# A change to a kernel

A Trainium2 kernel in Tile for eight cores. Each change is traced through the code before it is run; then its result is given, and at the end why.

## The inputs

From the reference program:

~~~python
D_MODEL = 2048
BATCH = 1
SEQ = 512
DEPTH = 1
HEAD_DIM = 64
N_Q_HEADS = 16
N_KV_HEADS = 2
Q_PER_KV = N_Q_HEADS // N_KV_HEADS
ATTN_WIDTH = N_Q_HEADS * HEAD_DIM
KV_WIDTH = N_KV_HEADS * HEAD_DIM
WINDOW = 128
BLOCK = 128
ROPE_THETA = 10000.0
CONV_WIDTH = D_MODEL - ATTN_WIDTH
CONV_GROUPS = CONV_WIDTH // HEAD_DIM
SHORT_CONV_K = 3
MIX_WIDTH = ATTN_WIDTH + CONV_WIDTH
IN_WIDTH = ATTN_WIDTH + 2 * KV_WIDTH + 3 * CONV_WIDTH
D_FF = 5632
FFN_CONV_K = 3
LN_EPS = 1e-5
DEEPNORM_ALPHA = (2 * DEPTH) ** 0.25
DEEPNORM_BETA = (8 * DEPTH) ** -0.25
NEG_INF = -1e30
kernel_name = "hymba_swa_sink_shortconv_convffn_deepnorm"
_drawn_inputs = setup_float32
def setup_float32(seed: int = 0) -> dict:
    key = jax.random.key(0)
    ks = jax.random.split(key, 12)
    f32 = jnp.float32
    x = jax.random.normal(ks[0], (BATCH, SEQ, D_MODEL), f32)
    w_in = jax.random.normal(ks[1], (DEPTH, D_MODEL, IN_WIDTH), f32) * D_MODEL ** -0.5
    attn_sinks = jax.random.normal(ks[2], (DEPTH, N_Q_HEADS), f32) * 0.5
    short_conv_w = jax.random.normal(ks[3], (DEPTH, SHORT_CONV_K, CONV_WIDTH), f32) * SHORT_CONV_K ** -0.5
    w_out = jax.random.normal(ks[4], (DEPTH, MIX_WIDTH, D_MODEL), f32) * (MIX_WIDTH ** -0.5 * DEEPNORM_BETA)
    ln1_g = 1.0 + 0.02 * jax.random.normal(ks[5], (DEPTH, D_MODEL), f32)
    ln1_b = 0.02 * jax.random.normal(ks[6], (DEPTH, D_MODEL), f32)
    ffn_w_up = jax.random.normal(ks[7], (DEPTH, D_MODEL, 2 * D_FF), f32) * D_MODEL ** -0.5
    ffn_conv_w = jax.random.normal(ks[8], (DEPTH, FFN_CONV_K, 2 * D_FF), f32) * FFN_CONV_K ** -0.5
    ffn_w_down = jax.random.normal(ks[9], (DEPTH, D_FF, D_MODEL), f32) * (D_FF ** -0.5 * DEEPNORM_BETA)
    ln2_g = 1.0 + 0.02 * jax.random.normal(ks[10], (DEPTH, D_MODEL), f32)
    ln2_b = 0.02 * jax.random.normal(ks[11], (DEPTH, D_MODEL), f32)
    return {"x": x, "w_in": w_in, "attn_sinks": attn_sinks, "short_conv_w": short_conv_w,
            "w_out": w_out, "ln1_g": ln1_g, "ln1_b": ln1_b, "ffn_w_up": ffn_w_up,
            "ffn_conv_w": ffn_conv_w, "ffn_w_down": ffn_w_down, "ln2_g": ln2_g, "ln2_b": ln2_b}
def setup_float32(seed=0):
    import zlib
    import numpy as np
    out = dict(_drawn_inputs(seed))
    spreads = {}
    factors = {'attn_sinks': 22.813, 'ln2_g': 8.208, 'ln2_b': 8.33}
    for name, (base, spread) in spreads.items():
        noise = np.random.default_rng([zlib.crc32(name.encode()), seed]).standard_normal(out[name].shape)
        drawn = base * np.exp(spread * noise) if base else spread * noise
        out[name] = __import__('jax').numpy.asarray(drawn.astype(out[name].dtype))
    for name, factor in factors.items():
        out[name] = (out[name] * factor).astype(out[name].dtype)
    return out
def setup_inputs():
    return {k: jnp.asarray(v).astype(jnp.bfloat16) for k, v in setup_float32(0).items()}
~~~

## The kernel

This version passes the check below.

~~~python
import numpy as np
import ml_dtypes
from concourse import bass, mybir
from concourse.replica_groups import get_hbm_peer
BF = mybir.dt.bfloat16
F32 = mybir.dt.float32
OP = mybir.AluOpType
AF = mybir.ActivationFunctionType
ALL = ("core_a", "core_b", "hbm")
OUT = ("hbm", "core_a", "core_b")
RS = (0, 2, 4, 6, 1, 3, 5, 7)
ALPHA = 2.0 ** 0.25
EPS = 1e-5
NEG = -1e30
H = 256
def input_shard_spec():
    return {
        "x": (None, None, "hbm"),
        "w_in": (None, "hbm", None),
        "w_out": (None, None, OUT),
        "ffn_w_down": (None, None, ALL),
        "short_conv_w": (None, None, ALL),
        "attn_sinks": (None, ALL),
    }
def _constants():
    mats = np.zeros((128, 4, 128), np.float32)
    mats[:, 0, :] = np.eye(128)
    for b in (0, 64):
        for i in range(32):
            mats[b + 32 + i, 1, b + i] = -1.0
            mats[b + i, 1, b + 32 + i] = 1.0
    for i in range(64):
        mats[i, 2, i] = 1.0
        mats[i, 2, 64 + i] = 1.0
    for b in (0, 64):
        for i in range(32):
            mats[32 + i, 3, b + i] = -1.0
            mats[i, 3, b + 32 + i] = 1.0
    inv = 10000.0 ** (-np.arange(32, dtype=np.float64) / 32)
    ang = np.arange(512, dtype=np.float64)[None, :] * inv[:, None]
    trig = np.stack([np.tile(np.cos(ang), (4, 1)), np.tile(np.sin(ang), (4, 1))], 1)
    return mats.astype(ml_dtypes.bfloat16), trig.astype(np.float32).astype(ml_dtypes.bfloat16)
def kernel(tc, ins, outs):
    nc = tc.nc
    PE, V, A, G, SP = nc.tensor, nc.vector, nc.scalar, nc.gpsimd, nc.sync
    x, w_in, w_up, w_dn = ins["x"], ins["w_in"], ins["ffn_w_up"], ins["ffn_w_down"]
    cw = ins["ffn_conv_w"]
    out = outs[0]
    mats_np, trig_np = _constants()
    mats_d = nc.inline_tensor(mats_np, name="c_mats")
    trig_d = nc.inline_tensor(trig_np, name="c_trig")
    from contextlib import ExitStack
    with ExitStack() as es:
        pp = es.enter_context(tc.sbuf_pool(name="pp", bufs=1))
        wp = es.enter_context(tc.sbuf_pool(name="wp", bufs=1))
        tp = es.enter_context(tc.sbuf_pool(name="tp", bufs=2))
        ps = es.enter_context(tc.psum_pool(name="ps", bufs=8))
        KB = 1024
        def bank(shape, dt, name):
            return ps.tile(shape, dt, tag="b", name=name)
        xin = wp.tile([128, 4, 1024], BF, name="xin", offset=0)
        xT = wp.tile([128, 8, 512], BF, name="xT", offset=16 * KB)
        rb = [wp.tile([128, H], BF, name=f"rb{i}", offset=24 * KB + 512 * i) for i in range(9)]
        sb = [wp.tile([128, H], BF, name=f"sb{i}", offset=(15 * KB + 512, 15 * KB)[i] if i < 2 else 24 * KB + 512 * (7 + i)) for i in range(9)]
        dgc = wp.tile([128, 3, 128], BF, name="dgc", offset=12 * KB)
        wi = [wp.tile([128, 8, 256], BF, name=f"wi{i}", offset=(32 + 4 * i) * KB) for i in range(5)]
        HW = H + 2
        hR = [[wp.tile([128, 8, HW], BF, name=f"hR{h}{j}", offset=52 * KB + (2 * h + j) * 4160) for j in range(2)] for h in range(2)]
        mR = [pp.tile([128, 8, H], BF, name=f"mR{i}") for i in range(4)]
        mRv = [[mR[h * 2 + p][:] for p in range(2)] for h in range(2)]
        sQ = [pp.tile([128, 8, 2], F32, name=f"sQ{i}") for i in range(4)]
        aR = [[pp.tile([128, 8, H], BF, name=f"aR{h}{j}") for j in range(5)] for h in range(2)]
        aHt = pp.tile([128, 8, H], BF, name="aHt")
        aH = [aHt[64 * h : 64 * h + 64, :, :] for h in range(2)]
        aHc = [pp.tile([128, 4, H], BF, name=f"aHc{h}") for h in range(2)]
        sR = [pp.tile([128, 8, 4], F32, name=f"sR{h}") for h in range(2)]
        recv = [m for m in mR] + [t for r in hR for t in r] + [t for r in aR for t in r] + [aHt] + sR + sQ + rb
        mats = pp.tile([128, 3, 128], BF, name="mats")
        identt = pp.tile([128, 128], BF, name="identt")
        trig = pp.tile([128, 2, 512], BF, name="trig")
        mask = pp.tile([128, 2, 256], BF, name="mask")
        wo = pp.tile([128, 16, 256], BF, name="wo")
        wuA = [pp.tile([128, 16, 256], BF, name=f"wuA{s}") for s in range(2)]
        KB0 = 9
        wuB0 = pp.tile([128, KB0, 960], BF, name="wuB0")
        xoT = pp.tile([128, 2, 512], BF, name="xoT")
        xoG = pp.tile([128, 2, 512], BF, name="xoG")
        vrows = pp.tile([64, 128], BF, name="vrows")
        vw = pp.tile([6, 2, 3, 128], BF, name="vw")
        vec = pp.tile([128, 72], F32, name="vec")
        gown = pp.tile([128, 2], F32, name="gown")
        gdn = pp.tile([128, 4], F32, name="gdn")
        sink = pp.tile([128, 2], F32, name="sink")
        sinkb = pp.tile([128, 2], BF, name="sinkb")
        kr = pp.tile([128, 640], BF, name="kr")
        vtok = pp.tile([128, 4, 64], BF, name="vtok")
        chs = pp.tile([128, 514], BF, name="chs")
        ones = pp.tile([128, 128], BF, name="ones")
        mhalf = pp.tile([128, 2], F32, name="mhalf")
        epst = pp.tile([128, 1], F32, name="epst")
        stc = pp.tile([128, 11, 2], F32, name="stc")
        kvR = aHt
        kvs = pp.tile([128, 256], BF, name="kvs")
        ident = identt[:]
        es.enter_context(tc.manual_schedule(engines={mybir.EngineType.PE, mybir.EngineType.Pool, mybir.EngineType.SP, mybir.EngineType.DVE, mybir.EngineType.Activation}))
        def after(d, e):
            tc.add_manual_dep(d.ins, e.ins.name, mybir.DependencyInfo(mybir.DependencyClass.Sync, mybir.DependencyReason.DATA), reason="pace")
        paced = []
        def pace(o, i):
            d = SP.dma_start(out=o, in_=i)
            if len(paced) >= 2:
                after(d, paced[-2])
            paced.append(d)
            return d
        V.memset(ones[:], 1.0)
        V.memset(vrows[32:64, :], 0.0)
        V.memset(vw[:], 0.0)
        G.memset(identt[:], 1.0)
        G.affine_select(out=identt[:], in_=identt[:], pattern=[[1, 128]], compare_op=OP.is_equal, fill=0.0, base=0, channel_multiplier=-1)
        def load_x(h, f0, f1):
            SP.dma_start(out=xin[:, 2 * h : 2 * h + 2, f0:f1], in_=x[0, h * H : (h + 1) * H, f0:f1].rearrange("(b p) f -> p b f", p=128))
        def load_wi(i, c0, k0, k1, fn):
            fn(wi[i][:, k0:k1, :], w_in[0, k0 * 128 : k1 * 128, c0].rearrange("(k p) f -> p k f", p=128))
        def plain(o, i):
            SP.dma_start(out=o, in_=i)
        for h in range(2):
            load_x(h, 0, 512)
            load_x(h, 512, 1024)
        pid = SP.partition_id()
        def cw_rows(t):
            SP.dma_start(out=vw[0:5, :, t, :], in_=cw3[t, :, bass.ds(pid * 704, 640)].rearrange("s (c f) -> c s f", c=5))
        def unit(c0):
            return bass.ds((pid // 2) * 256 + c0, 256)
        cw3 = cw[0, :, :].rearrange("t (s f) -> t s f", s=2)
        load_wi(1, unit(0), 0, 4, plain)
        load_wi(1, unit(0), 4, 8, plain)
        load_wi(0, slice(1024, 1280), 0, 8, plain)
        load_wi(2, unit(2304), 0, 8, plain)
        SP.dma_start(out=mats[:], in_=mats_d[:, 1:4, :])
        plain(trig[:], trig_d[:, :, :])
        load_wi(3, unit(3328), 0, 8, plain)
        SP.dma_start(out=sinkb[:], in_=ins["attn_sinks"][0, :].partition_broadcast(128))
        SP.dma_start(out=vrows[32:35, :], in_=ins["short_conv_w"][0, :, :])
        SP.dma_start(out=vrows[0:16, :], in_=ins["ln1_g"][0, :].rearrange("(k f) -> k f", f=128))
        SP.dma_start(out=vrows[16:32, :], in_=ins["ln1_b"][0, :].rearrange("(k f) -> k f", f=128))
        for t in range(3):
            cw_rows(t)
        SP.dma_start(out=vw[5:6, 0, :, :].rearrange("p t (s f) -> p (t s) f", s=2), in_=cw3[:, :, bass.ds(pid * 704 + 640, 64)].rearrange("t s f -> (t s) f"))
        def load_wuA(q, s):
            for e in (2 * q, 2 * q + 1):
                d = pace(wuA[s][:, e * 4 : e * 4 + 4, :], w_up[0, e * 512 : e * 512 + 512, bass.ds(pid * 704 + 5632 * s, 256)].rearrange("(k p) f -> p k f", p=128))
            return d
        def load_wuB(t, k0, ka, kb):
            for s in range(2):
                pace(t[:, ka - k0 : kb - k0, s * 512 : s * 512 + 448], w_up[0, ka * 128 : kb * 128, bass.ds(pid * 704 + 5632 * s + 256, 448)].rearrange("(k p) f -> p k f", p=128))
        V.memset(kvs[:, 192:256], 0.0)
        V.memset(epst[:], EPS)
        V.memset(mhalf[:], -0.5)
        V.memset(kr[:, 0:128], 0.0)
        V.memset(chs[:, 0:2], 0.0)
        G.memset(mask[:], 0.0)
        G.memset(mask[:, 0, 0:128], NEG)
        G.affine_select(out=mask[:], in_=mask[:], pattern=[[0, 2], [1, 256]], compare_op=OP.is_gt, fill=NEG, base=0, channel_multiplier=-1)
        G.affine_select(out=mask[:], in_=mask[:], pattern=[[0, 2], [-1, 256]], compare_op=OP.is_ge, fill=NEG, base=128, channel_multiplier=1)
        pidv = V.partition_id()
        pida = A.partition_id()
        dmy = pp.tile([128, 2], F32, name="dmy")
        A.activation(dmy[:], mhalf[:], AF.Exp)
        nsem = 1 + 4 + 6 + 12 + 8 + 6 + 9 + 1
        cc = es.enter_context(tc.collective(replica_groups=[list(range(8))], shared_outs=[t[:] for t in recv], sems=nsem))
        sem_i = [0]
        def gather(dst, src, acq):
            s = cc.sems[sem_i[0]]
            sem_i[0] += 1
            inc = cc.remote_dma_broadcast_einops(dst, src, remote_sem=s, repeat="R p f -> S p R f")
            cc.wait_inc(s, 16, acquire=[acq])
        def copy_to(eng, o, i):
            if eng is A:
                A.activation(o, i, AF.Copy)
            else:
                V.tensor_copy(o, i)
        nx = [0]
        lsem = cc.sems[nsem - 1]
        def send(t, n):
            i = nx[0]
            nx[0] += 1
            src, dst = sb[i][:, 0:n], rb[i][:, 0:n]
            A.activation(src.rearrange("p (o f) -> p o f", o=1), t[:, bass.ds(1 - pida % 2, 1), :], AF.Copy)
            sem = cc.sems[sem_i[0]]
            sem_i[0] += 1
            for arm in tc.SwitchCoreId([mybir.EngineType.Pool], n=128):
                peer = get_hbm_peer(arm.pa)
                cc.remote_dma(dst, src, remote_sem=sem, pid=peer.peer_pid, routing_id=arm.pa.rid, dma_engine_mask=peer.peer_dma_mask, local_sem=lsem)
            cc.wait_inc(sem, 16, acquire=[dst])
            return t, dst
        def merge(o, td):
            t, r = td
            V.tensor_tensor(o.rearrange("p (o f) -> p o f", o=1), t[:, bass.ds(pidv % 2, 1), :], r.rearrange("p (o f) -> p o f", o=1), op=OP.add)
        def trc(h, c):
            t = bank([128, 4, H], BF, f"xt{h}{c}")
            for kk in range(4):
                for b in range(2):
                    PE.transpose(t[:, kk, b * 128 : b * 128 + 128], xin[:, 2 * h + b, (4 * c + kk) * 128 : (4 * c + kk + 1) * 128], ident)
            for e, o in ((V, 0), (A, 2)):
                copy_to(e, xT[:, 4 * c + o : 4 * c + o + 2, h * H : (h + 1) * H], t[:, o : o + 2, :])
        def proj_sub(t, i, h, u):
            for k in range(8):
                PE.matmul(t[:, u, :], wi[i][:, k, u * 128 : u * 128 + 128], xT[:, k, h * H : (h + 1) * H], start=(k == 0), stop=(k == 7))
        def proj(i, h):
            t = bank([128, 2, H], F32, f"pj{i}{h}")
            for u in range(2):
                proj_sub(t, i, h, u)
            return t
        def cosv(h):
            return trig[:, 0, h * H : (h + 1) * H]
        def sinv(h):
            return trig[:, 1, h * H : (h + 1) * H]
        def kv_pre():
            wkv = wp.tile([128, 8, 256], BF, name="wkv", offset=8 * KB)
            xq = wp.tile([128, 8, 128], BF, name="xq", offset=13 * KB)
            V.tensor_copy(xq[:], xT[:, :, bass.ds((pidv // 2) * 128, 128)])
            for a in range(2):
                V.tensor_copy(wkv[:].rearrange("p k (g a c) -> p k g a c", a=2, g=2)[:, :, :, a, :], wi[0][:].rearrange("p k (a g c) -> p k g a c", a=2, g=2)[:, :, :, a, :])
            return wkv, xq
        def kv_proj(wx):
            t = bank([128, 2, 128], F32, "kvp")
            for g in range(2):
                for k in range(8):
                    PE.matmul(t[:, g, :], wx[0][:, k, g * 128 : g * 128 + 128], wx[1][:, k, :], start=(k == 0), stop=(k == 7))
            return t
        kvs_done = []
        def kv_send2(kvb):
            kd = bank([128, 2, 128], F32, "kd")
            PE.matmul(kd[:, 0, :], mats[:, 1, :], kvb[:], start=True, stop=True)
            PE.matmul(kd[:, 1, :], mats[:, 2, :], kvb[:], start=True, stop=True)
            vt = bank([128, 128], BF, "vt")
            PE.transpose(vt[:], kvb[:], ident)
            A.activation(kvs[:, 128:192], vt[:, 64:128], AF.Copy)
            v4 = pidv // 2
            t1 = tp.tile([128, 128], BF, tag="k1", bufs=1)
            t2 = tp.tile([128, 128], BF, tag="k2", bufs=1)
            V.tensor_tensor(t1[:], kd[:, 0, :], trig[:, 0, bass.ds(v4 * 128, 128)], op=OP.mult)
            V.tensor_tensor(t2[:], kd[:, 1, :], trig[:, 1, bass.ds(v4 * 128, 128)], op=OP.mult)
            kvs_done.append(V.tensor_tensor(kvs[:, 0:128], t1[:], t2[:], op=OP.add))
            gather(kvR[:], kvs[:], kvR[:])
        def kv_recv():
            kvg = kvR[:].rearrange("p (q g) f -> p q g f", g=2)
            V.tensor_scalar(kr[:, 128:640].rearrange("p (a o b) -> p a o b", a=4, o=1), kvg[:, :, bass.ds(pidv // 4, 1), 0:128], 0.125, None, op0=OP.mult)
            A.activation(vtok[:].rearrange("p q (o f) -> p q o f", o=1), kvg[:, :, bass.ds(pida // 4, 1), 128:192], AF.Copy)
        def q_post(h, qb):
            qd = bank([128, H], F32, f"qd{h}")
            PE.matmul(qd[:], mats[:, 0, :], qb[:], start=True, stop=True)
            t1 = tp.tile([128, H], BF, tag="t1")
            t2 = tp.tile([128, H], BF, tag="t2")
            qr = tp.tile([128, H], BF, tag="qr")
            V.tensor_tensor(t1[:], qb[:], cosv(h), op=OP.mult)
            V.tensor_tensor(t2[:], qd[:], sinv(h), op=OP.mult)
            V.tensor_tensor(qr[:], t1[:], t2[:], op=OP.add)
            return qr
        def scores(h, qr):
            sps = []
            for hd in range(2):
                sp = bank([128, 2, 256], F32, f"sp{h}{hd}")
                for b in range(2):
                    PE.matmul(sp[:, b, :], qr[hd * 64 : hd * 64 + 64, b * 128 : (b + 1) * 128],
                              kr[hd * 64 : hd * 64 + 64, (2 * h + b) * 128 : (2 * h + b) * 128 + 256], start=True, stop=True)
                sps.append(sp)
            return sps
        sm_t = {}
        def smx_a(h, hd, sp):
            if hd == 0:
                sm_t[h] = [wp.tile([128, 2, 2, 256], F32, name=f"ss{h}", offset=4 * KB * h),
                           wp.tile([128, 4, 256], BF, name=f"pu{h}", offset=(8 + 2 * h) * KB)]
                for tag in ("mx", "ng", "ek", "sm", "dn"):
                    w = tp.tile([128, 4], F32, tag=tag, name=tag)
                    sm_t[h].append(w)
            ss, pu, mx, ng, ek, sm, dn = sm_t[h]
            u = slice(2 * hd, 2 * hd + 2)
            for b in range(2):
                V.tensor_tensor_reduce(out=ss[:, hd, b, :], in0=sp[:, b, :], in1=mask[:, h + b if h == 0 else 1, :],
                                       scale=1.0, scalar=sink[:, hd : hd + 1], op0=OP.add, op1=OP.max,
                                       accum_out=mx[:, hd * 2 + b : hd * 2 + b + 1])
            V.tensor_scalar(ng[:, u], mx[:, u], -1.0, None, op0=OP.mult)
            for b in range(2):
                i = hd * 2 + b
                A.activation(pu[:, i, :], ss[:, hd, b, :], AF.Exp, bias=ng[:, i : i + 1], accum_out=sm[:, i : i + 1])
            A.activation(ek[:, u], ng[:, u], AF.Exp, bias=sink[:, hd : hd + 1])
        def smx_b(h, hd):
            ss, pu, mx, ng, ek, sm, dn = sm_t[h]
            u = slice(2 * hd, 2 * hd + 2)
            V.tensor_tensor(dn[:, u], sm[:, u], ek[:, u], op=OP.add)
            V.reciprocal(dn[:, u], dn[:, u])
            for b in range(2):
                i = hd * 2 + b
                V.tensor_scalar(pu[:, i, :], pu[:, i, :], dn[:, i : i + 1], None, op0=OP.mult)
        def ptr(h, pn):
            pT = wp.tile([128, 8, 128], BF, name=f"pT{h}", offset=(12 + 2 * h) * KB)
            t = bank([128, 8, 128], BF, f"pt{h}")
            for u in range(4):
                for kb in range(2):
                    PE.transpose(t[:, u * 2 + kb, :], pn[:, u, kb * 128 : (kb + 1) * 128], ident)
            V.tensor_copy(pT[:], t[:])
            return pT
        def pv(h, pT):
            o = bank([128, H], F32, f"pv{h}")
            for hd in range(2):
                for b in range(2):
                    kbs = [kb for kb in range(2) if 2 * h + b - 1 + kb >= 0]
                    for kb in kbs:
                        PE.matmul(o[hd * 64 : hd * 64 + 64, b * 128 : (b + 1) * 128], vtok[:, 2 * h + b - 1 + kb, :],
                                  pT[:, (hd * 2 + b) * 2 + kb, :], start=(kb == kbs[0]), stop=(kb == kbs[-1]))
            ma = tp.tile([128, H], BF, tag="ma")
            gates.append(A.activation(ma[:], o[:], AF.Copy))
            gather(mRv[h][0], ma[:], mR[2 * h][:])
        gates = []
        def conv_c(h, td):
            cb = tp.tile([128, H], BF, tag="cb")
            merge(cb[:], td)
            return cb
        def conv_h(h, td, cb):
            b0 = h * H
            hm = tp.tile([128, H], BF, tag="hm", bufs=1)
            merge(hm[:], td)
            V.tensor_tensor(chs[:, 2 + b0 : 2 + b0 + H], hm[:], cb[:], op=OP.mult)
        def conv_taps(h):
            b0 = h * H
            y = bank([128, H], F32, f"cv{h}")
            for i in range(3):
                PE.matmul(y[:], dgc[:, i, :], chs[:, i + b0 : i + b0 + H], start=(i == 0), stop=(i == 2))
            return y
        def conv_b(h, t, y3):
            mc = tp.tile([128, H], BF, tag="mc", bufs=2)
            bm = tp.tile([128, H], BF, tag="hm", bufs=1)
            merge(bm[:], t)
            gates.append(V.tensor_tensor(mc[:], bm[:], y3[:], op=OP.mult))
            gather(mRv[h][1], mc[:], mR[2 * h + 1][:])
        last_mm = [None]
        def op_mm(t, h, j, p):
            for i in range(8):
                last_mm[0] = PE.matmul(t[:], wo[:, p * 8 + i, j * 128 : (j + 1) * 128], mRv[h][p][:, i, :], start=(p == 1 and i == 0), stop=(p == 0 and i == 7))
        wm = bank([128, 128], F32, "warm")
        for i in range(22):
            PE.matmul(wm[:], ones[:], ones[:], start=True, stop=True)
        for h in range(2):
            trc(h, 0)
            trc(h, 1)
        wx = kv_pre()
        qA = send(proj(1, 0), H)
        qB = send(proj(1, 1), H)
        qbA = tp.tile([128, H], BF, tag="qb")
        merge(qbA[:], qA)
        kvt = send(kv_proj(wx), 128)
        qbB = tp.tile([128, H], BF, tag="qb")
        t = bank([128, 2, H], F32, "pj20")
        proj_sub(t, 2, 0, 0)
        kvb = tp.tile([128, 128], BF, tag="kvb", bufs=1)
        merge(kvb[:], kvt)
        merge(qbB[:], qB)
        V.tensor_copy(sink[:], sinkb[:])
        proj_sub(t, 2, 0, 1)
        cA = send(t, H)
        kv_send2(kvb)
        pace(wi[4][:], w_in[0, :, unit(1280)].rearrange("(k p) f -> p k f", p=128))
        after(paced[-1], kvs_done[0])
        for e in range(4):
            d = pace(wo[:, 8 - e // 2 * 8 + e % 2 * 4 : 12 - e // 2 * 8 + e % 2 * 4, :], ins["w_out"][0, (8 - e // 2 * 8 + e % 2 * 4) * 128 : (12 - e // 2 * 8 + e % 2 * 4) * 128, :].rearrange("(k p) f -> p k f", p=128))
        load_wuA(0, 0)
        load_wuA(1, 0)
        qrA = q_post(0, qbA)
        cB = send(proj(2, 1), H)
        cbA = conv_c(0, cA)
        qrB = q_post(1, qbB)
        vp = bank([128, 128], BF, "vp")
        for i in range(6):
            PE.transpose(vp[:, i * 6 : i * 6 + 6], vw[:, i % 2, i // 2, :], identt[0:6, 0:6])
        PE.transpose(vp[:, 64:128], vrows[:], identt[0:64, 0:64])
        V.tensor_copy(vec[:, 0:36], vp[:, 0:36])
        V.tensor_copy(vec[:, 36:71], vp[:, 64:99])
        for i in range(3):
            V.tensor_scalar(dgc[:, i, :], ident, vec[:, 68 + i : 69 + i], None, op0=OP.mult)
        hA = send(proj(3, 0), H)
        kv_recv()
        cbB = conv_c(1, cB)
        A.activation(xoT[:], xT[:, bass.ds((pida // 2) * 2, 2), :], AF.Copy, scale=ALPHA)
        t = proj(3, 1)
        spA = scores(0, qrA)
        hB = send(t, H)
        conv_h(0, hA, cbA)
        spB = scores(1, qrB)
        y3A = conv_taps(0)
        smx_a(0, 0, spA[0])
        smx_a(0, 1, spA[1])
        tbA = proj(4, 0)
        bA = send(tbA, H)
        smx_a(1, 0, spB[0])
        conv_h(1, hB, cbB)
        smx_a(1, 1, spB[1])
        y3B = conv_taps(1)
        tbB = proj(4, 1)
        bB = send(tbB, H)
        smx_b(0, 0)
        smx_b(0, 1)
        conv_b(0, bA, y3A)
        pTA = ptr(0, sm_t[0][1])
        smx_b(1, 0)
        smx_b(1, 1)
        pv(0, pTA)
        conv_b(1, bB, y3B)
        tA = [bank([128, H], F32, f"opA{j}") for j in range(2)]
        tB = [bank([128, H], F32, f"opB{j}") for j in range(2)]
        cc.wait_inc(lsem, 16 * nx[0], acquire_for_writing=[t[:] for t in sb], block_collective=True)
        op_mm(tA[0], 0, 0, 1)
        pTB = ptr(1, sm_t[1][1])
        op_mm(tA[1], 0, 1, 1)
        pv(1, pTB)
        for q in range(2):
            load_wuA(q, 1)
            if q == 0:
                after(paced[-2], gates[-1])
        A.activation(dmy[:], mhalf[:], AF.Silu)
        V.tensor_copy(gown[:, 0:2], vec[:, bass.ds((pidv % 2) * 8 + (pidv // 2) * 2 + 36, 2)])
        V.tensor_scalar(gdn[:, 0:2], vec[:, bass.ds(pidv * 2 + 36, 2)], -1.0, None, op0=OP.mult)
        V.tensor_copy(gdn[:, 2:4], vec[:, bass.ds(pidv * 2 + 52, 2)])
        for j in range(2):
            V.tensor_scalar(xoG[:, j, :], xoT[:, j, :], gown[:, j : j + 1], None, op0=OP.mult)
        for j in range(2):
            hx = hR[0][j][:].rearrange("p (m k) f -> p m k f", k=2)
            g4, b4 = (vec[:, o : o + 16].rearrange("p (k m j) -> p m k j", k=2, m=4)[:, :, :, j : j + 1] for o in (36, 52))
            V.tensor_scalar(hx[:, :, :, H : H + 1], g4, -1.0, None, op0=OP.mult)
            V.tensor_copy(hx[:, :, :, H + 1 : H + 2], b4)
        wd = wp.tile([128, 44, 256], BF, name="wd", offset=16 * KB)
        us = [wp.tile([128, 516], BF, name=f"us{c}", offset=16 * KB + 44 * 512 + c * 1056) for c in range(11)]
        x1o = wp.tile([128, 2, 512], BF, name="x1o", offset=50 * KB)
        for c in range(11):
            V.memset(us[c][:, 0:2], 0.0)
        def oproj(h, j, t):
            op_mm(t, h, j, 0)
            hg = tp.tile([128, H], BF, tag=("hg", "mc")[h], bufs=2)
            V.scalar_tensor_tensor(hg[:], t[:], gown[:, j : j + 1], xoG[:, j, h * H : (h + 1) * H], op0=OP.mult, op1=OP.add)
            gather(hR[h][j][:, :, 0:H], hg[:], hR[h][j][:])
            hb = tp.tile([128, H], BF, tag=f"hb{j}")
            V.tensor_tensor(hb[:], xoT[:, j, h * H : (h + 1) * H], t[:], op=OP.add)
            sq = tp.tile([128, H], BF, tag=f"sq{j}", bufs=1)
            A.activation(sq[:], hb[:], AF.Square)
            return hb, sq
        def stats(h, hs):
            t = bank([128, 4], F32, f"st{h}")
            for tb in range(2):
                for s in range(2):
                    for j in range(2):
                        PE.matmul(t[:, tb * 2 + s : tb * 2 + s + 1], hs[j][s][:, tb * 128 : (tb + 1) * 128], ones[:, 0:1], start=(j == 0), stop=(j == 1))
            sf = tp.tile([128, 4], F32, tag="sf")
            A.activation(sf[:], t[:], AF.Copy)
            gather(sR[h][:], sf[:], sR[h][:])
        def rstd_of(tot, n, tag):
            me = tp.tile([128, n, 2], F32, tag=tag + "me")
            V.tensor_scalar(me[:], tot, 1.0 / 2048, None, op0=OP.mult)
            m2 = tp.tile([128, n], F32, tag=tag + "m2")
            V.tensor_tensor(m2[:], me[:, :, 0], me[:, :, 0], op=OP.mult)
            va = tp.tile([128, n], F32, tag=tag + "va")
            V.scalar_tensor_tensor(va[:], me[:, :, 1], EPS, m2[:], op0=OP.add, op1=OP.subtract)
            rs = tp.tile([128, n], F32, tag=tag + "rs")
            G.tensor_tensor(rs[:], va[:], mhalf[:, 0:n], op=OP.pow)
            mr = tp.tile([128, n], F32, tag=tag + "mr")
            V.tensor_tensor(mr[:], me[:, :, 0], rs[:], op=OP.mult)
            return rs, mr
        def ln1_scale(h):
            tot = tp.tile([128, 2, 2], F32, tag="tot")
            V.tensor_reduce(tot[:].rearrange("p a b -> p (a b)"), sR[h][:].rearrange("p r c -> p c r"), axis=mybir.AxisListType.X, op=OP.add)
            rs, mr = rstd_of(tot[:], 2, "l1")
            dg = tp.tile([128, 4, 128], BF, tag="dg", bufs=1)
            for i, v in enumerate((rs, mr)):
                for tb in range(2):
                    V.tensor_scalar(dg[:, i * 2 + tb, :], ident, v[:, tb : tb + 1], None, op0=OP.mult)
            return dg
        def ln1_bc(h, dg):
            t = bank([128, 2, H], F32, f"bc{h}")
            for i in range(2):
                for tb in range(2):
                    PE.matmul(t[:, i, tb * 128 : (tb + 1) * 128], ones[:], dg[:, i * 2 + tb, :], start=True, stop=True)
            bc = tp.tile([128, 2, H], BF, tag="bc")
            V.tensor_copy(bc[:, 0, :], t[:, 0, :])
            A.activation(bc[:, 1, :], t[:, 1, :], AF.Copy)
            return bc
        def own_x1(h, bc, hs):
            for j in range(2):
                w = x1o[:, j, h * H : (h + 1) * H]
                m = tp.tile([128, H], BF, tag=f"sq{j}", bufs=1)
                V.tensor_scalar(m[:], bc[:, 1, :], gdn[:, j : j + 1], gdn[:, 2 + j : 3 + j], op0=OP.mult, op1=OP.add)
                wv = w.rearrange("p (o f) -> p o f", o=1)
                V.tensor_tensor(wv, hR[h][j][:, bass.ds((pidv % 4) * 2 + pidv // 4, 1), 0:H], bc[:, 0:1, :], op=OP.mult)
                V.tensor_tensor(w, w, m[:], op=OP.add)
        KO = [(r, j) for j in range(2) for r in RS]
        def wslice(c, k):
            s, j = divmod(c, 5)
            if c < 10 and j < 2:
                return wuA[s][:, k, j * 128 : j * 128 + 128]
            t, kk = (wuB0, k) if k < KB0 else (wuB1, k - KB0)
            o = 384 if c == 10 else s * 512 + (j - 2) * 128
            return t[:, kk, o : o + 128]
        def up_mm(c, h):
            n = HW if h == 0 else H
            t = bank([128, HW], F32, f"up{h}{c}")
            for i, (r, j) in enumerate(KO):
                PE.matmul(t[:, 0:n], wslice(c, (r % 2) * 8 + r // 2 * 2 + j), hR[h][j][:, r, 0:n], start=(i == 0), stop=(i == 15))
            return t
        def cvec(c, tap):
            i = tap * 12 + (5 if c == 10 else c if c < 5 else c + 1)
            return vec[:, i : i + 1]
        pend = []
        va_of = {}
        def flush_a():
            if pend:
                c, h, v0 = pend[0]
                b0 = h * H
                v1 = tp.tile([128, H], BF, tag="y2", bufs=3)
                V.scalar_tensor_tensor(v1[:], us[c][:, 1 + b0 : 1 + b0 + H], cvec(c, 1), v0[:], op0=OP.mult, op1=OP.add)
                pend[0] = (c, h, v1)
        def flush_b():
            if not pend:
                return
            c, h, v1 = pend.pop()
            b0 = h * H
            v2 = tp.tile([128, H], BF, tag="y1", bufs=3)
            V.scalar_tensor_tensor(v2[:], us[c][:, b0 : b0 + H], cvec(c, 0), v1[:], op0=OP.mult, op1=OP.add)
            sa = tp.tile([128, H], BF, tag="qb")
            if c < 5:
                A.activation(sa[:], v2[:], AF.Silu)
                va_of[h] = sa
            elif c < 10:
                at = tp.tile([128, H], BF, tag="ma")
                V.tensor_tensor(at[:], va_of[h][:], v2[:], op=OP.mult)
                gather(aR[h][c - 5][:], at[:], aR[h][c - 5][:])
            else:
                A.activation(sa[64:128, :], v2[0:64, :], AF.Silu)
                att = tp.tile([128, H], BF, tag="mc", bufs=2)
                at = att[64 * h : 64 * h + 64, :]
                V.tensor_tensor(at, sa[64:128, :], v2[64:128, :], op=OP.mult)
                gather(aH[h], at, aH[h])
        def conv_u(c, h, t, bc):
            b0 = h * H
            if h == 0:
                V.tensor_copy(stc[:, c, :], t[:, H : H + 2])
            z = tp.tile([128, H], BF, tag="t1")
            m = tp.tile([128, H], BF, tag="t2")
            v0 = tp.tile([128, H], BF, tag="qr")
            u = us[c][:, 2 + b0 : 2 + b0 + H]
            A.activation(m[:], bc[:, 1, :], AF.Identity, scale=stc[:, c, 0:1], bias=stc[:, c, 1:2])
            V.tensor_tensor(z[:], t[:, 0:H], bc[:, 0, :], op=OP.mult)
            flush_a()
            V.tensor_tensor(u, z[:], m[:], op=OP.add)
            A.activation(v0[:], u, AF.Copy, scale=cvec(c, 2))
            flush_b()
            pend.append((c, h, v0))
        def half_copy(h):
            av = aH[h].rearrange("p (i e) f -> p e i f", e=2)
            V.tensor_copy(aHc[h][0:64, :, :], av[:, 0, :, :])
            V.tensor_copy(aHc[h][64:128, :, :], av[:, 1, :, :])
        hsA = [oproj(0, j, tA[j]) for j in range(2)]
        op_mm(tB[0], 1, 0, 1)
        op_mm(tB[1], 1, 1, 1)
        hsB = [oproj(1, 0, tB[0])]
        stats(0, hsA)
        hsB.append(oproj(1, 1, tB[1]))
        wuB1 = wp.tile([128, 16 - KB0, 960], BF, name="wuB1", offset=0)
        after(tc_first := SP.dma_start(out=wuB0[:, 0:5, 0:448], in_=w_up[0, 0:640, bass.ds(pid * 704 + 256, 448)].rearrange("(k p) f -> p k f", p=128)), last_mm[0])
        paced.append(tc_first)
        pace(wuB0[:, 0:5, 512:960], w_up[0, 0:640, bass.ds(pid * 704 + 5632 + 256, 448)].rearrange("(k p) f -> p k f", p=128))
        load_wuB(wuB0, 0, 5, 9)
        load_wuB(wuB1, KB0, KB0, 13)
        load_wuB(wuB1, KB0, 13, 16)
        for r in range(8):
            pace(wd[:, r * 5 : r * 5 + 5, :], w_dn[0, r * 704 : r * 704 + 640, :].rearrange("(j p) f -> p j f", p=128))
        wdv = w_dn[0, :, :].rearrange("(i e q) f -> e q i f", i=4, e=2)
        for e in range(2):
            pace(wd[e * 64 : e * 64 + 64, 40:44, :], wdv[e, 640:704, :, :])
        ta = up_mm(0, 0)
        dgA = ln1_scale(0)
        stats(1, hsB)
        tg = up_mm(5, 0)
        bcA = ln1_bc(0, dgA)
        conv_u(0, 0, ta, bcA)
        ta = up_mm(1, 0)
        conv_u(5, 0, tg, bcA)
        dgB = ln1_scale(1)
        tg = up_mm(6, 0)
        conv_u(1, 0, ta, bcA)
        t0 = up_mm(0, 1)
        bcB = ln1_bc(1, dgB)
        conv_u(6, 0, tg, bcA)
        for c in (0, 5, 1, 6):
            t = up_mm(c, 1) if c else t0
            conv_u(c, 1, t, bcB)
        for j in range(2, 5):
            for c in (j, 5 + j):
                t = up_mm(c, 0)
                conv_u(c, 0, t, bcA)
            if j == 2:
                for w in (wuB0, wuB1):
                    V.tensor_copy(w[:, :, 448:512], w[:, :, 896:960])
        for h in range(2):
            t = up_mm(10, h)
            conv_u(10, h, t, (bcA, bcB)[h])
        own_x1(0, bcA, hsA)
        for j in range(2, 5):
            for c in (j, 5 + j):
                t = up_mm(c, 1)
                conv_u(c, 1, t, bcB)
            if j == 2:
                own_x1(1, bcB, hsB)
                half_copy(0)
            if j == 3:
                half_copy(1)
        flush_a()
        flush_b()
        A.activation(dmy[:], epst[:].to_broadcast([128, 2]), AF.Sqrt)
        x1t = wp.tile([128, 4, 256], BF, name="x1t", offset=13 * KB + 512)
        xp = bank([128, 4, 256], BF, "x1ps")
        for tb in range(4):
            for j in range(2):
                PE.transpose(xp[:, tb, j * 128 : (j + 1) * 128], x1o[:, j, tb * 128 : (tb + 1) * 128], ident)
        A.activation(x1t[:], xp[:], AF.Copy)
        gb = wp.tile([128, 2, 256], BF, name="gb", offset=52 * KB)
        for i, nm in enumerate(("ln2_g", "ln2_b")):
            SP.dma_start(out=gb[:, i, :], in_=ins[nm][0, bass.ds(pid * 256, 256)].partition_broadcast(128))
        def down(tb):
            h, o0 = tb // 2, (tb % 2) * 128
            t = bank([128, 256], F32, f"dn{tb}")
            n = 0
            for j in range(5):
                for r in range(8):
                    PE.matmul(t[:], aR[h][j][:, r, o0 : o0 + 128], wd[:, r * 5 + j, :], start=(n == 0), stop=False)
                    n += 1
            for i in range(4):
                PE.matmul(t[:], aHc[h][:, i, o0 : o0 + 128], wd[:, 40 + i, :], start=False, stop=(i == 3))
            o = tp.tile([128, 256], BF, tag="ho")
            sf = tp.tile([128, 2], F32, tag="so")
            sr = tp.tile([128, 1], F32, tag="sr")
            V.scalar_tensor_tensor(o[:], x1t[:, tb, :], ALPHA, t[:], op0=OP.mult, op1=OP.add, accum_out=sr[:])
            sq = tp.tile([128, 256], BF, tag="cb")
            V.tensor_scalar(sf[:, 0:1], sr[:], 1.0 / 2048, None, op0=OP.mult)
            A.activation(sq[:], o[:], AF.Square, scale=2048.0 ** -0.5, accum_out=sf[:, 1:2])
            gather(sQ[tb][:], sf[:], sQ[tb][:])
            return o
        def store(r0, n, t):
            SP.dma_start(out=out[0, r0 : r0 + n, :], in_=t.rearrange("p r f -> p (r f)"))
        def ln2(tb, o):
            tot = tp.tile([128, 2], F32, tag="tot2")
            V.tensor_reduce(tot[:], sQ[tb][:].rearrange("p r c -> p c r"), axis=mybir.AxisListType.X, op=OP.add)
            va = tp.tile([128, 1], F32, tag="l2va")
            V.scalar_tensor_tensor(va[:], tot[:, 0:1], tot[:, 0:1], tot[:, 1:2], op0=OP.mult, op1=OP.subtract)
            sd = tp.tile([128, 1], F32, tag="l2sd")
            A.activation(sd[:], va[:], AF.Sqrt, bias=epst[:, 0:1], scale=-1.0)
            c1 = tp.tile([128, 256], BF, tag="hb0")
            V.scalar_tensor_tensor(c1[:], o[:], tot[:, 0:1], gb[:, 0, :], op0=OP.subtract, op1=OP.mult)
            rs = tp.tile([128, 1], F32, tag="l2rs")
            V.reciprocal(rs[:], sd[:])
            y = tp.tile([128, 256], BF, tag="hb1")
            V.scalar_tensor_tensor(y[:], c1[:], rs[:, 0:1], gb[:, 1, :], op0=OP.mult, op1=OP.add)
            if tb >= 2:
                for g in range(4):
                    p = slice(32 * g, 32 * g + 32)
                    gather(mR[tb][p, :, :], y[p, :], mR[tb][p, :, :])
                for g in range(4):
                    p = slice(32 * g, 32 * g + 32)
                    store(tb * 128 + 32 * g, 32, mR[tb][p, :, :])
                return
            gather(mR[tb][:], y[:], mR[tb][:])
            store(tb * 128, 128, mR[tb][:])
        for tb in range(4):
            ln2(tb, down(tb))
~~~

## The check

Each version is built for the chip and then run in the instruction-level simulator with its race detector on. The run must end, and the outputs must be finite and agree with the reference within bounds. A version can fail by a data race, a semaphore race, a deadlock, NaN or inf, wrong values, a read of memory that it has not written, or a refusal by the build. The simulator fills memory that was never written with NaN and refuses most reads of bytes that still belong to an earlier tile. Tile gives a tile its slot at its first write; tiles of one tag take their slots in the order in which the code first writes them, while other ready work may be reordered; a deadlock over slots is found when the kernel is built. The race detector takes semaphore waits and drains, with what follows from them, as order. Queue order serves between TensorE's matmuls and transposes, except in the row-tile case below; on another engine it does not order a compute instruction's write after an earlier compute instruction's read, whatever the distance. It also counts as data races, when nothing orders them, two engines on one PSUM bank and 32-partition quadrant, reads included; two matmuls from different row tiles of one tiling mode into one bank and quadrant; and two Pool instructions in which different Q7 cores both read or both write the same 16 partitions, the cores being counted from each operand's start partition. A wait on an engine's compute instruction covers its earlier compute instructions. Most reads of SBUF or PSUM bytes last written under another tensor's name are refused, padding included.

## Change 1, to the kernel above

~~~diff
--- before.py
+++ after.py
@@ -61,8 +61,7 @@
         xin = wp.tile([128, 4, 1024], BF, name="xin", offset=0)
         xT = wp.tile([128, 8, 512], BF, name="xT", offset=16 * KB)
         rb = [wp.tile([128, H], BF, name=f"rb{i}", offset=24 * KB + 512 * i) for i in range(9)]
-        sb = [wp.tile([128, H], BF, name=f"sb{i}", offset=(15 * KB + 512, 15 * KB)[i] if i < 2 else 24 * KB + 512 * (7 + i)) for i in range(9)]
-        dgc = wp.tile([128, 3, 128], BF, name="dgc", offset=12 * KB)
+        sb = [wp.tile([128, H], BF, name=f"sb{i}", offset=24 * KB + 512 * (9 + i)) for i in range(7)]
         wi = [wp.tile([128, 8, 256], BF, name=f"wi{i}", offset=(32 + 4 * i) * KB) for i in range(5)]
         HW = H + 2
         hR = [[wp.tile([128, 8, HW], BF, name=f"hR{h}{j}", offset=52 * KB + (2 * h + j) * 4160) for j in range(2)] for h in range(2)]
@@ -135,10 +134,10 @@
         load_wi(1, unit(0), 0, 4, plain)
         load_wi(1, unit(0), 4, 8, plain)
         load_wi(0, slice(1024, 1280), 0, 8, plain)
-        load_wi(2, unit(2304), 0, 8, plain)
         SP.dma_start(out=mats[:], in_=mats_d[:, 1:4, :])
         plain(trig[:], trig_d[:, :, :])
-        load_wi(3, unit(3328), 0, 8, plain)
+        load_wi(2, unit(2304), 0, 8, plain)
+        load_wi(3, unit(3328), 0, 4, plain)
         SP.dma_start(out=sinkb[:], in_=ins["attn_sinks"][0, :].partition_broadcast(128))
         SP.dma_start(out=vrows[32:35, :], in_=ins["short_conv_w"][0, :, :])
         SP.dma_start(out=vrows[0:16, :], in_=ins["ln1_g"][0, :].rearrange("(k f) -> k f", f=128))
@@ -184,6 +183,8 @@
         def send(t, n):
             i = nx[0]
             nx[0] += 1
+            if i >= 7:
+                sb.append(wp.tile([128, H], BF, name=f"sb{i}", offset=26 * KB + 512 * (7 + i)))
             src, dst = sb[i][:, 0:n], rb[i][:, 0:n]
             A.activation(src.rearrange("p (o f) -> p o f", o=1), t[:, bass.ds(1 - pida % 2, 1), :], AF.Copy)
             sem = cc.sems[sem_i[0]]
@@ -195,7 +196,7 @@
             return t, dst
         def merge(o, td):
             t, r = td
-            V.tensor_tensor(o.rearrange("p (o f) -> p o f", o=1), t[:, bass.ds(pidv % 2, 1), :], r.rearrange("p (o f) -> p o f", o=1), op=OP.add)
+            return V.tensor_tensor(o.rearrange("p (o f) -> p o f", o=1), t[:, bass.ds(pidv % 2, 1), :], r.rearrange("p (o f) -> p o f", o=1), op=OP.add)
         def trc(h, c):
             t = bank([128, 4, H], BF, f"xt{h}{c}")
             for kk in range(4):
@@ -285,13 +286,11 @@
                 i = hd * 2 + b
                 A.activation(pu[:, i, :], ss[:, hd, b, :], AF.Exp, bias=ng[:, i : i + 1], accum_out=sm[:, i : i + 1])
             A.activation(ek[:, u], ng[:, u], AF.Exp, bias=sink[:, hd : hd + 1])
-        def smx_b(h, hd):
+        def smx_b(h):
             ss, pu, mx, ng, ek, sm, dn = sm_t[h]
-            u = slice(2 * hd, 2 * hd + 2)
-            V.tensor_tensor(dn[:, u], sm[:, u], ek[:, u], op=OP.add)
-            V.reciprocal(dn[:, u], dn[:, u])
-            for b in range(2):
-                i = hd * 2 + b
+            V.tensor_tensor(dn[:], sm[:], ek[:], op=OP.add)
+            V.reciprocal(dn[:], dn[:])
+            for i in range(4):
                 V.tensor_scalar(pu[:, i, :], pu[:, i, :], dn[:, i : i + 1], None, op0=OP.mult)
         def ptr(h, pn):
             pT = wp.tile([128, 8, 128], BF, name=f"pT{h}", offset=(12 + 2 * h) * KB)
@@ -337,7 +336,7 @@
         last_mm = [None]
         def op_mm(t, h, j, p):
             for i in range(8):
-                last_mm[0] = PE.matmul(t[:], wo[:, p * 8 + i, j * 128 : (j + 1) * 128], mRv[h][p][:, i, :], start=(p == 1 and i == 0), stop=(p == 0 and i == 7))
+                last_mm[0] = PE.matmul(t[:], wo[:, p * 8 + i, j * 128 : (j + 1) * 128], mRv[h][p][:, i, :], start=(p == 0 and i == 0), stop=(p == 1 and i == 7))
         wm = bank([128, 128], F32, "warm")
         for i in range(22):
             PE.matmul(wm[:], ones[:], ones[:], start=True, stop=True)
@@ -346,77 +345,82 @@
             trc(h, 1)
         wx = kv_pre()
         qA = send(proj(1, 0), H)
-        qB = send(proj(1, 1), H)
+        t = bank([128, 2, H], F32, "pj11")
+        proj_sub(t, 1, 1, 0)
+        kvt = send(kv_proj(wx), 128)
+        proj_sub(t, 1, 1, 1)
+        qB = send(t, H)
         qbA = tp.tile([128, H], BF, tag="qb")
         merge(qbA[:], qA)
-        kvt = send(kv_proj(wx), 128)
-        qbB = tp.tile([128, H], BF, tag="qb")
+        kvb = tp.tile([128, 128], BF, tag="kvb", bufs=1)
+        kv_in = [merge(kvb[:], kvt)]
         t = bank([128, 2, H], F32, "pj20")
         proj_sub(t, 2, 0, 0)
-        kvb = tp.tile([128, 128], BF, tag="kvb", bufs=1)
-        merge(kvb[:], kvt)
-        merge(qbB[:], qB)
-        V.tensor_copy(sink[:], sinkb[:])
-        proj_sub(t, 2, 0, 1)
-        cA = send(t, H)
         kv_send2(kvb)
+        load_wi(3, unit(3328), 4, 8, pace)
+        after(paced[-1], kv_in[0])
         pace(wi[4][:], w_in[0, :, unit(1280)].rearrange("(k p) f -> p k f", p=128))
         after(paced[-1], kvs_done[0])
         for e in range(4):
-            d = pace(wo[:, 8 - e // 2 * 8 + e % 2 * 4 : 12 - e // 2 * 8 + e % 2 * 4, :], ins["w_out"][0, (8 - e // 2 * 8 + e % 2 * 4) * 128 : (12 - e // 2 * 8 + e % 2 * 4) * 128, :].rearrange("(k p) f -> p k f", p=128))
+            d = pace(wo[:, 4 * e : 4 * e + 4, :], ins["w_out"][0, e * 512 : e * 512 + 512, :].rearrange("(k p) f -> p k f", p=128))
         load_wuA(0, 0)
         load_wuA(1, 0)
+        qbB = tp.tile([128, H], BF, tag="qb")
+        merge(qbB[:], qB)
+        V.tensor_copy(sink[:], sinkb[:])
         qrA = q_post(0, qbA)
+        proj_sub(t, 2, 0, 1)
+        cA = send(t, H)
+        qrB = q_post(1, qbB)
         cB = send(proj(2, 1), H)
-        cbA = conv_c(0, cA)
-        qrB = q_post(1, qbB)
         vp = bank([128, 128], BF, "vp")
         for i in range(6):
             PE.transpose(vp[:, i * 6 : i * 6 + 6], vw[:, i % 2, i // 2, :], identt[0:6, 0:6])
         PE.transpose(vp[:, 64:128], vrows[:], identt[0:64, 0:64])
-        V.tensor_copy(vec[:, 0:36], vp[:, 0:36])
-        V.tensor_copy(vec[:, 36:71], vp[:, 64:99])
+        cbA = conv_c(0, cA)
+        kv_recv()
+        spA = scores(0, qrA)
+        A.activation(vec[:, 0:36], vp[:, 0:36], AF.Copy)
+        A.activation(vec[:, 36:71], vp[:, 64:99], AF.Copy)
+        dgc = wp.tile([128, 3, 128], BF, name="dgc", offset=32 * KB)
         for i in range(3):
-            V.tensor_scalar(dgc[:, i, :], ident, vec[:, 68 + i : 69 + i], None, op0=OP.mult)
-        hA = send(proj(3, 0), H)
-        kv_recv()
-        cbB = conv_c(1, cB)
-        A.activation(xoT[:], xT[:, bass.ds((pida // 2) * 2, 2), :], AF.Copy, scale=ALPHA)
-        t = proj(3, 1)
-        spA = scores(0, qrA)
-        hB = send(t, H)
-        conv_h(0, hA, cbA)
+            A.activation(dgc[:, i, :], ident, AF.Copy, scale=vec[:, 68 + i : 69 + i])
         spB = scores(1, qrB)
-        y3A = conv_taps(0)
         smx_a(0, 0, spA[0])
         smx_a(0, 1, spA[1])
+        hA = send(proj(3, 0), H)
+        cbB = conv_c(1, cB)
+        smx_a(1, 0, spB[0])
+        smx_a(1, 1, spB[1])
+        hB = send(proj(3, 1), H)
+        conv_h(0, hA, cbA)
+        smx_b(0)
         tbA = proj(4, 0)
         bA = send(tbA, H)
-        smx_a(1, 0, spB[0])
+        y3A = conv_taps(0)
+        pTA = ptr(0, sm_t[0][1])
         conv_h(1, hB, cbB)
-        smx_a(1, 1, spB[1])
+        smx_b(1)
+        t = bank([128, 2, H], F32, "pj41")
+        proj_sub(t, 4, 1, 0)
+        pv(0, pTA)
+        proj_sub(t, 4, 1, 1)
+        bB = send(t, H)
         y3B = conv_taps(1)
-        tbB = proj(4, 1)
-        bB = send(tbB, H)
-        smx_b(0, 0)
-        smx_b(0, 1)
+        pTB = ptr(1, sm_t[1][1])
         conv_b(0, bA, y3A)
-        pTA = ptr(0, sm_t[0][1])
-        smx_b(1, 0)
-        smx_b(1, 1)
-        pv(0, pTA)
+        pv(1, pTB)
         conv_b(1, bB, y3B)
-        tA = [bank([128, H], F32, f"opA{j}") for j in range(2)]
-        tB = [bank([128, H], F32, f"opB{j}") for j in range(2)]
-        cc.wait_inc(lsem, 16 * nx[0], acquire_for_writing=[t[:] for t in sb], block_collective=True)
-        op_mm(tA[0], 0, 0, 1)
-        pTB = ptr(1, sm_t[1][1])
-        op_mm(tA[1], 0, 1, 1)
-        pv(1, pTB)
+        A.activation(xoT[:], xT[:, bass.ds((pida // 2) * 2, 2), :], AF.Copy, scale=ALPHA)
         for q in range(2):
             load_wuA(q, 1)
             if q == 0:
                 after(paced[-2], gates[-1])
+        tA = [bank([128, H], F32, f"opA{j}") for j in range(2)]
+        tB = [bank([128, H], F32, f"opB{j}") for j in range(2)]
+        cc.wait_inc(lsem, 16 * nx[0], acquire_for_writing=[t[:] for t in sb], block_collective=True)
+        for j in range(2):
+            op_mm(tA[j], 0, j, 0)
         A.activation(dmy[:], mhalf[:], AF.Silu)
         V.tensor_copy(gown[:, 0:2], vec[:, bass.ds((pidv % 2) * 8 + (pidv // 2) * 2 + 36, 2)])
         V.tensor_scalar(gdn[:, 0:2], vec[:, bass.ds(pidv * 2 + 36, 2)], -1.0, None, op0=OP.mult)
@@ -434,7 +438,7 @@
         for c in range(11):
             V.memset(us[c][:, 0:2], 0.0)
         def oproj(h, j, t):
-            op_mm(t, h, j, 0)
+            op_mm(t, h, j, 1)
             hg = tp.tile([128, H], BF, tag=("hg", "mc")[h], bufs=2)
             V.scalar_tensor_tensor(hg[:], t[:], gown[:, j : j + 1], xoG[:, j, h * H : (h + 1) * H], op0=OP.mult, op1=OP.add)
             gather(hR[h][j][:, :, 0:H], hg[:], hR[h][j][:])
@@ -556,9 +560,9 @@
             av = aH[h].rearrange("p (i e) f -> p e i f", e=2)
             V.tensor_copy(aHc[h][0:64, :, :], av[:, 0, :, :])
             V.tensor_copy(aHc[h][64:128, :, :], av[:, 1, :, :])
+        for j in range(2):
+            op_mm(tB[j], 1, j, 0)
         hsA = [oproj(0, j, tA[j]) for j in range(2)]
-        op_mm(tB[0], 1, 0, 1)
-        op_mm(tB[1], 1, 1, 1)
         hsB = [oproj(1, 0, tB[0])]
         stats(0, hsA)
         hsB.append(oproj(1, 1, tB[1]))
~~~

### Trace

1. The hunks, in diff order.
- `sb` shrinks to 7 tiles at 24 KiB + 512·(9+i); the early `dgc` at 12 KiB goes.
- `wi[2]` loads after `trig`; `wi[3]` gets only k 0..4 at first.
- `send` creates `sb7` and `sb8` at 26 KiB + 512·(7+i).
- `merge` returns its instruction.
- `smx_b` works on all four columns at once.
- `op_mm` swaps the start and stop roles of p=0 and p=1.
- The main sequence is reordered: kv before qB, a paced second half of `wi[3]`, `wo` in ascending order, `vec` and a new `dgc` by ScalarE, `pTB` and `pv(1)` before the `lsem` wait, `xoT` later.
- `oproj` uses p=1, and the p=0 halves of `tB` precede it.

2. Bytes of `sb`. i=0 is at 28.5 KiB and i=6 ends at 32 KiB. `rb` is 24 to 28.5 KiB, `xT` ends at 24, `wi[0]` starts at 32. sb7 = 26K+512·14 = 33 KiB, sb8 = 33.5 to 34 KiB. `dgc` is 768 B at 32 KiB, ending at 32.75. The three share `wi[0]`'s range (32 to 36) and are disjoint from each other. Does anything still read `wi[0]` then? Its only reader is `wkv` filling in `kv_pre` on VectorE, at the front of the program; `kv_proj` reads `wkv`. A first write of sb7 or `dgc` waits for that release, which depends on nothing later. The full [128,256] and all three `dgc` slices are written under their own names before being read.

3. Does the list length match the indices? Sends run qA 0, kvt 1, qB 2, cA 3, cB 4, hA 5, hB 6, bA 7, bB 8. At i=7 `sb` has 7 entries, the append makes index 7 valid; i=8 likewise. `wait_inc(lsem, 16 * nx[0]...)` comes after all nine: 144, with all nine tiles acquired. `wd` (16 to 38 KiB) overwrites them only later. kvt's n=128 uses `sb[1]` and `rb[1]` in the same order on every core. The number of semaphores drawn is unchanged.

4. Space formerly used by sb0/sb1 and `dgc`. pT0 is 12 to 14 KiB, pT1 14 to 16. Under them lie now only `xq` (13 to 15), read by `kv_proj`. Thus `pTB` before the `lsem` wait overwrites no send source.

5. `dgc` is a closure name; it is bound in the body before `conv_taps(0)`. Is the ScalarE form legal? `A.activation(dgc[:, i, :], ident, AF.Copy, scale=vec[:, 68 + i : 69 + i])` takes a [128,1] pointer scale; the Trainium skill's ScalarE page gives scale as an immediate or a per-partition operand. `vec` 36..70 takes `vp` 64..98, so columns 68..70 are `vrows` rows 32..34, the conv taps. Both `vp` ranges were written by the transposes. A bf16 PSUM read by ScalarE is legal.

6. `wi[3]`. Half 0..4 is plain, half 4..8 through `pace`, with `after(paced[-1], kv_in[0])`. `kv_in[0]` is the kvb merge, already traced, now returned. SP stalls until then; the merge needs x, `wi[0]` and the kvt exchange, whose loads are earlier on SP. `wi[4]` waits for `kvs_done[0]`, needing `mats` and `trig`, also earlier. The next `pace` waits on `paced[-2]`, the `wi[3]` half. Later `gates[-1]` is conv_b(1): it needs `wi[4]`, loaded earlier on SP. No cycle.

7. PSUM slots, tag "b", 8 slots, in order of first write: 1 warm, 2-5 xt, 6 pj10, 7 pj11, 8 kvp, 9 pj20, 10 kd, 11 vt, 12 qd0, 13 qd1, 14 pj21, 15 vp, 16-19 sp, 20 pj30, 21 pj31, 22 pj40, 23 cv0, 24 pt0, 25 pj41, 26 pv0, 27 cv1, 28 pt1, 29 pv1, 30-31 opA, 32-33 opB, 34 st0. With 8 slots one is free for tile n at the latest once tiles 1 to n−8 are released: does a release of tile n−8 itself need later PE work?
- 15 needs at most pj11: merge qB, in V's order before q_post(0).
- 17 needs at most pj20: `conv_c(0)`, preceded on V by both q_post, whose qd tiles are 12 and 13.
- 22 needs at most pj21: `conv_c(1)`, preceded by smx_a(0,·), needing 16 and 17.
- 23 needs at most vp: ScalarE copies, preceded by `vtok` from the kv gather.
- 26 needs at most sp10: smx_a(1,0), emitted earlier.
- 29 needs at most pj31: conv_h(1), preceded on V by the pT0 copy, needing 24.
- 30 needs at most pj40: conv_b(0), preceded by the pT1 copy, needing 28.
- 33 needs at most pj41: conv_b(1), emitted before.
Every release precedes its user in the queues' dependency order.

8. Can ScalarE block an exchange? Its order is cB, vtok, vec, dgc, exps of smx_a(0), hA, exps of smx_a(1), hB, bA, ma of pv(0), bB, ma of pv(1). pv(0) lies on PE before the second half of `pj41`, so bB waits only on earlier work. All cores run this same order, so the peer's half arrives too.

9. `proj_sub` split over other matmuls: pj11's u=1 start clears the bank's has_written bits while u=0 is already complete; the Trainium skill's PSUM page says only bits are cleared, not data. The same holds for pj20 and pj41, and the interleaved groups lie in other banks. A send by ScalarE and a merge by VectorE on one bank are serialised by the dependency tracking.

10. `op_mm`: start at p=0,i=0, stop at p=1,i=7. Calls: tA j=0,1 with p=0, tB with p=0, then `oproj` with p=1 on each. Each sum starts once, in a bank of its own. `wo[:, 4e:4e+4]` takes rows 512e, so index p·8+i still meets the same weight rows.

11. `smx_b(h)` follows both hd of `smx_a(h)`, so sm, ek and pu are fully written. `chs`: taps(0) read 0..257, conv_h(1) writes 258..513, disjoint; taps(1) run after conv_h(1). Tag hm (one buffer) is used in V's order: conv_h 0, conv_h 1, conv_b 0, conv_b 1. mc and ma keep their order.

12. `xoT` moves after conv_b(1); its first reader is `xoG`, later still, and `wd` over `xT` comes after. `sink` is copied before smx_a. `kr` is filled before scores.

13. No place leads to a failure. The riskiest new access is the write of sb7 and `dgc` over `wi[0]`, closed by `kv_pre` being the sole reader of `wi[0]`, with disjoint bytes. What remains is the builder's treatment of the late-made tiles under manual scheduling; the forecast is a pass.

Verdict before the run: it passes the check (chance of passing: 83 in 100).

### Result

The version passed the check.

## Why change 1 passed

A near version deadlocked:

~~~text
concourse.bass_interp.DeadlockException: Deadlock detected!
Tile pT0_1618 (needed by I-1628, InstTensorCopy from kernel.py::300) is waiting for a slot of tag 'offset=12288 bytes=2048 bufs=1 align_bytes=32' of pool 'wp' (bufs=1); live tiles on the bytes of that tag's free slots: dgc_126.
If tiles on the same bytes must be live at the same time, give one of them other bytes, for example with offset= or a larger ring window.
Core 0, ins I-1630, InstTensorTensor from kernel.py::198 deadlocked waiting for instruction I-1628, InstTensorCopy from kernel.py::300 to start in instruction I-1630
[cut]
~~~

From that version to this one:

~~~diff
--- before.py
+++ after.py
@@ -62,6 +62,5 @@
         xT = wp.tile([128, 8, 512], BF, name="xT", offset=16 * KB)
         rb = [wp.tile([128, H], BF, name=f"rb{i}", offset=24 * KB + 512 * i) for i in range(9)]
-        sb = [wp.tile([128, H], BF, name=f"sb{i}", offset=(15 * KB + 512, 15 * KB)[i] if i < 2 else 24 * KB + 512 * (7 + i)) for i in range(9)]
-        dgc = wp.tile([128, 3, 128], BF, name="dgc", offset=12 * KB)
+        sb = [wp.tile([128, H], BF, name=f"sb{i}", offset=24 * KB + 512 * (9 + i)) for i in range(7)]
         wi = [wp.tile([128, 8, 256], BF, name=f"wi{i}", offset=(32 + 4 * i) * KB) for i in range(5)]
         HW = H + 2
@@ -185,4 +184,6 @@
             i = nx[0]
             nx[0] += 1
+            if i >= 7:
+                sb.append(wp.tile([128, H], BF, name=f"sb{i}", offset=26 * KB + 512 * (7 + i)))
             src, dst = sb[i][:, 0:n], rb[i][:, 0:n]
             A.activation(src.rearrange("p (o f) -> p o f", o=1), t[:, bass.ds(1 - pida % 2, 1), :], AF.Copy)
@@ -382,4 +383,5 @@
         A.activation(vec[:, 0:36], vp[:, 0:36], AF.Copy)
         A.activation(vec[:, 36:71], vp[:, 64:99], AF.Copy)
+        dgc = wp.tile([128, 3, 128], BF, name="dgc", offset=32 * KB)
         for i in range(3):
             A.activation(dgc[:, i, :], ident, AF.Copy, scale=vec[:, 68 + i : 69 + i])
~~~

The riskiest place is the life of `dgc`. Change 1 emits `pTA = ptr(0, sm_t[0][1])` before `conv_h(1, hB, cbB)` and `y3B = conv_taps(1)`, while `conv_taps(1)` is the last reader of `dgc`.

In the near version `dgc` sat at 12 KiB, so its 768 bytes lay inside pT0's 12 to 14 KiB. The VectorE copy into pT0 (I-1628) then needs `dgc` released. That needs `conv_taps(1)`, which reads the `chs` columns written by `conv_h(1)`, whose first VectorE instruction is a merge, traced next on that engine after the pT0 copy; line 198 of the near version is the instruction in `merge`, and the message has I-1630 from that line waiting for I-1628. The message names `pT0_1618`, the 12288 offset, `dgc_126` and this wait. On TensorE, `pv(0, pTA)` also precedes `conv_taps(1)`.

Here `dgc = wp.tile([128, 3, 128], BF, name="dgc", offset=32 * KB)` puts it over `wi[0]`, whose only readers are the copies in `kv_pre`, long finished. No tile between there and `conv_taps(1)` needs those bytes; `wd` comes later. The rule, from the message and the check's text: a tile's first write waits until the live tile on its bytes is released.

The kernel before change 1 had the same overlap, but ran both `conv_taps` before `ptr(0)`.

The `sb` move also takes sb0 and sb1 off pT1's 14 to 16 KiB; whether leaving them would fail is not run.

The trace in hindsight. The forecast was right. Step 2 decided it: `wi[0]` is read only in `kv_pre`, and sb7 (33 KiB), sb8 (33.5 KiB) and `dgc` (32 to 32.75 KiB) are disjoint.

The slot order in step 7 recounts correctly, from 1 for `warm` to 34 for `st0`.

Step 4 is true: with `dgc` moved, only `xq` lies under pT0 and pT1. It does not say why the move matters: pT0 is now written while `conv_taps(1)` still needs `dgc`, which on shared bytes is the near version's deadlock.

The pass settles the doubt in step 13 about late-made tiles for the builder. It settles nothing about timing on a chip.

To carry over. When a reorder moves the first write of a tile with a fixed offset ahead of the last reader of another tile on the same bytes, check whether that reader depends on work queued behind the write on its engine.
